# Rescheduling the operand splits of the FFN down projection and the final accumulator additions into x, on the scalar and vector engines

A Trainium2 kernel in raw Bass, reviewed for correctness before it was run.

## The reference

~~~python
import jax, jax.numpy as jnp
from jax import lax
import numpy as np
D_MODEL = 1024
BATCH = 1
SEQ = 1024
DEPTH = 2
DEC_BATCH = 8
DEC_SEQ = 1
PAST_LEN = 4096
PAGE_SIZE = 128
HEAD_DIM = 64
A_WIDTH = D_MODEL // 2
CONV_W = 3
B_HEADS = (D_MODEL // 2) // HEAD_DIM
B_KV_HEADS = 2
SWA_WINDOW = 128
C_WIDTH = D_MODEL // 2
POOL_WINDOWS = (2, 4, 8, 16)
POOL_GROUPS = len(POOL_WINDOWS)
POOL_GC = C_WIDTH // POOL_GROUPS
POOL_PAD = max(POOL_WINDOWS) - 1
D_HEADS = (D_MODEL // 2) // HEAD_DIM
DIL_PATTERNS = ((128, 1), (512, 4), (2048, 16))
DIL_MAX_WINDOW = max(w for w, _ in DIL_PATTERNS)
MEM_LEN = 256
CA_HEADS = 4
CA_HEAD_DIM = D_MODEL // CA_HEADS
FFN_HIDDEN = -(-8 * D_MODEL // (3 * 256)) * 256
N_EVEN = (DEPTH + 1) // 2
N_ODD = DEPTH // 2
EVEN_IN = 3 * A_WIDTH + (B_HEADS + 2 * B_KV_HEADS) * HEAD_DIM
EVEN_SPLITS = (A_WIDTH, 2 * A_WIDTH, 3 * A_WIDTH, 3 * A_WIDTH + B_HEADS * HEAD_DIM,
               3 * A_WIDTH + (B_HEADS + B_KV_HEADS) * HEAD_DIM)
EVEN_MIX = A_WIDTH + B_HEADS * HEAD_DIM
ODD_IN = C_WIDTH + 3 * D_HEADS * HEAD_DIM
ODD_SPLITS = (C_WIDTH, C_WIDTH + D_HEADS * HEAD_DIM, C_WIDTH + 2 * D_HEADS * HEAD_DIM)
ODD_MIX = C_WIDTH + D_HEADS * HEAD_DIM
RMS_EPS = 1e-6
NEG_INF = -1e30
kernel_name = "hybrid_conv_swa_pool_dilated_decoder_step"
def rms_norm(x, g):
    xf = x.astype(jnp.float32)
    y = xf * lax.rsqrt(jnp.mean(xf * xf, axis=-1, keepdims=True) + RMS_EPS)
    return (y * g.astype(jnp.float32)).astype(x.dtype)
def attend(q, k, v, mask):
    *lead, tq, h, dh = q.shape
    hk = k.shape[-2]
    qg = q.reshape(*lead, tq, hk, h // hk, dh)
    s = jnp.einsum("...qhgd,...khd->...hgqk", qg, k, preferred_element_type=jnp.float32) * (dh ** -0.5)
    s = jnp.where(mask[..., None, None, :, :], s, NEG_INF)
    lse = jax.nn.logsumexp(s, axis=-1)
    p = jnp.exp(s - lse[..., None]).astype(v.dtype)
    o = jnp.einsum("...hgqk,...khd->...qhgd", p, v).reshape(*lead, tq, h, dh)
    lse = jnp.swapaxes(lse.reshape(*lead, h, tq), -1, -2)
    return o, lse
def band_attn(q, k, v, window):
    bn, L, h, dh = q.shape
    blk = window
    nb = -(-L // blk)
    pad = nb * blk - L
    qb = jnp.pad(q, ((0, 0), (0, pad), (0, 0), (0, 0))).reshape(bn, nb, blk, h, dh)
    def key_blocks(a):
        a = jnp.pad(a, ((0, 0), (blk, pad), (0, 0), (0, 0))).reshape(bn, nb + 1, blk, a.shape[2], dh)
        return jnp.concatenate([a[:, :-1], a[:, 1:]], axis=2)
    kb, vb = key_blocks(k), key_blocks(v)
    ki = jnp.arange(2 * blk)
    delta = (jnp.arange(blk)[:, None] + blk) - ki[None, :]
    kabs = (jnp.arange(nb)[:, None, None] - 1) * blk + ki[None, None, :]
    mask = (delta >= 0)[None] & (delta <= window)[None] & (kabs >= 0)
    o, lse = attend(qb, kb, vb, mask)
    return o.reshape(bn, nb * blk, h, dh)[:, :L], lse.reshape(bn, nb * blk, h)[:, :L]
def apply_sinks(o, lse, sinks):
    gate = jax.nn.sigmoid(lse - sinks.astype(jnp.float32))
    return (o * gate[..., None]).astype(o.dtype)
def combine_branches(outs, lses):
    wts = jax.nn.softmax(jnp.stack(lses), axis=0)
    y = sum(wts[i][..., None] * outs[i] for i in range(len(outs)))
    return y.astype(outs[0].dtype)
def dilated_prompt(q, k, v):
    bn, L, h, dh = q.shape
    outs, lses = [], []
    for w, d in DIL_PATTERNS:
        def sub(a):
            return a.reshape(bn, L // d, d, a.shape[2], dh).transpose(0, 2, 1, 3, 4).reshape(bn * d, L // d, a.shape[2], dh)
        o, lse = band_attn(sub(q), sub(k), sub(v), w // d)
        outs.append(o.reshape(bn, d, L // d, h, dh).transpose(0, 2, 1, 3, 4).reshape(bn, L, h, dh))
        lses.append(lse.reshape(bn, d, L // d, h).transpose(0, 2, 1, 3).reshape(bn, L, h))
    return combine_branches(outs, lses)
def dilated_sample(q, k_buf, v_buf, k, v):
    bn, t, h, dh = q.shape
    nbuf = k_buf.shape[1]
    kc = jnp.concatenate([k_buf, k], axis=1)
    vc = jnp.concatenate([v_buf, v], axis=1)
    qpos = PAST_LEN + jnp.arange(t)
    outs, lses = [], []
    for w, d in DIL_PATTERNS:
        kpos = qpos[:, None] - d * jnp.arange(w // d + 1)[None, :]
        idx = jnp.clip(kpos - (PAST_LEN - nbuf), 0, nbuf + t - 1)
        o, lse = attend(q[:, :, None], kc[:, idx], vc[:, idx], (kpos >= 0)[:, None, :])
        outs.append(o[:, :, 0])
        lses.append(lse[:, :, 0])
    return combine_branches(outs, lses)
def short_conv(upad, w):
    L = upad.shape[1] - (CONV_W - 1)
    return sum(w[i] * upad[:, i:i + L] for i in range(CONV_W))
def pool_mix(upad, u, pos, pool_w, pool_scale):
    bn, L, c = u.shape
    cs = jnp.pad(jnp.cumsum(upad.astype(jnp.float32), axis=1), ((0, 0), (1, 0), (0, 0)))
    top = cs[:, POOL_PAD + 1:]
    means = []
    for g, w in enumerate(POOL_WINDOWS):
        sl = slice(g * POOL_GC, (g + 1) * POOL_GC)
        win_sum = top[:, :, sl] - cs[:, POOL_PAD + 1 - w:POOL_PAD + 1 - w + L, sl]
        cnt = jnp.minimum(pos + 1, w).astype(jnp.float32)[:, None]
        means.append(win_sum / cnt)
    dlt = (jnp.concatenate(means, axis=-1) - u.astype(jnp.float32)).astype(u.dtype)
    y = jnp.einsum("blgc,gcd->blgd", dlt.reshape(bn, L, POOL_GROUPS, POOL_GC), pool_w)
    return y.reshape(bn, L, c) * pool_scale
def even_mixer_prompt(h, w_in, conv_w, sinks, w_out):
    bn, L, _ = h.shape
    bg, cg, xa, q, k, v = jnp.split(h @ w_in, EVEN_SPLITS, axis=-1)
    u = cg * xa
    upad = jnp.concatenate([jnp.zeros((bn, CONV_W - 1, A_WIDTH), u.dtype), u], axis=1)
    ya = bg * short_conv(upad, conv_w)
    q = q.reshape(bn, L, B_HEADS, HEAD_DIM)
    k = k.reshape(bn, L, B_KV_HEADS, HEAD_DIM)
    v = v.reshape(bn, L, B_KV_HEADS, HEAD_DIM)
    o, lse = band_attn(q, k, v, SWA_WINDOW)
    yb = apply_sinks(o, lse, sinks)
    out = jnp.concatenate([ya, yb.reshape(bn, L, -1)], axis=-1) @ w_out
    keep = min(SWA_WINDOW, L)
    return out, u[:, L - (CONV_W - 1):], k[:, L - keep:], v[:, L - keep:]
def even_mixer_sample(h, conv_buf, k_buf, v_buf, w_in, conv_w, sinks, w_out):
    bn, t, _ = h.shape
    bg, cg, xa, q, k, v = jnp.split(h @ w_in, EVEN_SPLITS, axis=-1)
    upad = jnp.concatenate([conv_buf, cg * xa], axis=1)
    ya = bg * short_conv(upad, conv_w)
    q = q.reshape(bn, t, B_HEADS, HEAD_DIM)
    k = k.reshape(bn, t, B_KV_HEADS, HEAD_DIM)
    v = v.reshape(bn, t, B_KV_HEADS, HEAD_DIM)
    nbuf = k_buf.shape[1]
    kc = jnp.concatenate([k_buf, k], axis=1)
    vc = jnp.concatenate([v_buf, v], axis=1)
    qpos = PAST_LEN + jnp.arange(t)
    kpos = PAST_LEN - nbuf + jnp.arange(nbuf + t)
    delta = qpos[:, None] - kpos[None, :]
    o, lse = attend(q, kc, vc, (delta >= 0) & (delta <= SWA_WINDOW))
    yb = apply_sinks(o, lse, sinks)
    out = jnp.concatenate([ya, yb.reshape(bn, t, -1)], axis=-1) @ w_out
    return out, upad[:, -(CONV_W - 1):], k, v
def odd_mixer_prompt(h, w_in, pool_w, pool_scale, w_out):
    bn, L, _ = h.shape
    uc, q, k, v = jnp.split(h @ w_in, ODD_SPLITS, axis=-1)
    upad = jnp.concatenate([jnp.zeros((bn, POOL_PAD, C_WIDTH), uc.dtype), uc], axis=1)
    yc = pool_mix(upad, uc, jnp.arange(L), pool_w, pool_scale)
    q = q.reshape(bn, L, D_HEADS, HEAD_DIM)
    k = k.reshape(bn, L, D_HEADS, HEAD_DIM)
    v = v.reshape(bn, L, D_HEADS, HEAD_DIM)
    yd = dilated_prompt(q, k, v)
    out = jnp.concatenate([yc, yd.reshape(bn, L, -1)], axis=-1) @ w_out
    keep = min(DIL_MAX_WINDOW, L)
    return out, uc[:, L - POOL_PAD:], k[:, L - keep:], v[:, L - keep:]
def odd_mixer_sample(h, pool_buf, k_buf, v_buf, w_in, pool_w, pool_scale, w_out):
    bn, t, _ = h.shape
    uc, q, k, v = jnp.split(h @ w_in, ODD_SPLITS, axis=-1)
    upad = jnp.concatenate([pool_buf, uc], axis=1)
    yc = pool_mix(upad, uc, PAST_LEN + jnp.arange(t), pool_w, pool_scale)
    q = q.reshape(bn, t, D_HEADS, HEAD_DIM)
    k = k.reshape(bn, t, D_HEADS, HEAD_DIM)
    v = v.reshape(bn, t, D_HEADS, HEAD_DIM)
    yd = dilated_sample(q, k_buf, v_buf, k, v)
    out = jnp.concatenate([yc, yd.reshape(bn, t, -1)], axis=-1) @ w_out
    return out, upad[:, -POOL_PAD:], k, v
def memory_kv(mem, g, w_kv):
    bn, m, _ = mem.shape
    mk, mv = jnp.split(rms_norm(mem, g) @ w_kv, 2, axis=-1)
    return mk.reshape(bn, m, CA_HEADS, CA_HEAD_DIM), mv.reshape(bn, m, CA_HEADS, CA_HEAD_DIM)
def cross_attn(h, mk, mv, w_q, w_o):
    bn, L, _ = h.shape
    q = (h @ w_q).reshape(bn, L, CA_HEADS, CA_HEAD_DIM)
    o, _ = attend(q, mk, mv, jnp.ones((L, mk.shape[1]), dtype=bool))
    return o.reshape(bn, L, -1) @ w_o
def swiglu(h, w_in, w_out):
    g, u = jnp.split(h @ w_in, 2, axis=-1)
    return (jax.nn.silu(g) * u) @ w_out
def setup_inputs(seed: int = 0) -> dict:
    key = jax.random.key(seed)
    ks = iter(jax.random.split(key, 40))
    def nrm(shape, scale=1.0):
        return scale * jax.random.normal(next(ks), shape, jnp.float32)
    swa_keep = min(SWA_WINDOW, PAST_LEN)
    dil_keep = min(DIL_MAX_WINDOW, PAST_LEN)
    return {
        "x_prompt": nrm((BATCH, SEQ, D_MODEL)),
        "x_sample": nrm((DEC_BATCH, DEC_SEQ, D_MODEL)),
        "mem_prompt": nrm((BATCH, MEM_LEN, D_MODEL)),
        "cache_conv": nrm((N_EVEN, DEC_BATCH, CONV_W - 1, A_WIDTH)),
        "cache_swa_k": nrm((N_EVEN, DEC_BATCH, swa_keep, B_KV_HEADS, HEAD_DIM)),
        "cache_swa_v": nrm((N_EVEN, DEC_BATCH, swa_keep, B_KV_HEADS, HEAD_DIM)),
        "state_pool": nrm((N_ODD, DEC_BATCH, POOL_PAD, C_WIDTH)),
        "cache_dil_k": nrm((N_ODD, DEC_BATCH, dil_keep, D_HEADS, HEAD_DIM)),
        "cache_dil_v": nrm((N_ODD, DEC_BATCH, dil_keep, D_HEADS, HEAD_DIM)),
        "cache_mem_k": nrm((DEPTH, DEC_BATCH, MEM_LEN, CA_HEADS, CA_HEAD_DIM)),
        "cache_mem_v": nrm((DEPTH, DEC_BATCH, MEM_LEN, CA_HEADS, CA_HEAD_DIM)),
        "norm_mix": 1.0 + nrm((DEPTH, D_MODEL), 0.05),
        "norm_ca": 1.0 + nrm((DEPTH, D_MODEL), 0.05),
        "norm_mem": 1.0 + nrm((DEPTH, D_MODEL), 0.05),
        "norm_ffn": 1.0 + nrm((DEPTH, D_MODEL), 0.05),
        "norm_final": 1.0 + nrm((D_MODEL,), 0.05),
        "w_in_even": nrm((N_EVEN, D_MODEL, EVEN_IN), D_MODEL ** -0.5),
        "conv_w": nrm((N_EVEN, CONV_W, A_WIDTH), CONV_W ** -0.5),
        "sinks": nrm((N_EVEN, B_HEADS), 0.5),
        "w_out_even": nrm((N_EVEN, EVEN_MIX, D_MODEL), EVEN_MIX ** -0.5),
        "w_in_odd": nrm((N_ODD, D_MODEL, ODD_IN), D_MODEL ** -0.5),
        "pool_w": nrm((N_ODD, POOL_GROUPS, POOL_GC, POOL_GC), POOL_GC ** -0.5),
        "pool_scale": 1.0 + nrm((N_ODD, C_WIDTH), 0.1),
        "w_out_odd": nrm((N_ODD, ODD_MIX, D_MODEL), ODD_MIX ** -0.5),
        "w_ca_q": nrm((DEPTH, D_MODEL, CA_HEADS * CA_HEAD_DIM), D_MODEL ** -0.5),
        "w_ca_kv": nrm((DEPTH, D_MODEL, 2 * CA_HEADS * CA_HEAD_DIM), D_MODEL ** -0.5),
        "w_ca_o": nrm((DEPTH, CA_HEADS * CA_HEAD_DIM, D_MODEL), (CA_HEADS * CA_HEAD_DIM) ** -0.5),
        "w_ffn_in": nrm((DEPTH, D_MODEL, 2 * FFN_HIDDEN), D_MODEL ** -0.5),
        "w_ffn_out": nrm((DEPTH, FFN_HIDDEN, D_MODEL), FFN_HIDDEN ** -0.5),
    }
def reference(x_prompt, x_sample, mem_prompt, cache_conv, cache_swa_k, cache_swa_v, state_pool,
              cache_dil_k, cache_dil_v, cache_mem_k, cache_mem_v, norm_mix, norm_ca, norm_mem,
              norm_ffn, norm_final, w_in_even, conv_w, sinks, w_out_even, w_in_odd, pool_w,
              pool_scale, w_out_odd, w_ca_q, w_ca_kv, w_ca_o, w_ffn_in, w_ffn_out):
    xp, xs = x_prompt, x_sample
    conv_p, swak_p, swav_p, pool_p, dilk_p, dilv_p, memk_p, memv_p = [], [], [], [], [], [], [], []
    conv_s, swak_s, swav_s, pool_s, dilk_s, dilv_s = [], [], [], [], [], []
    for l in range(DEPTH):
        hp = rms_norm(xp, norm_mix[l])
        hs = rms_norm(xs, norm_mix[l])
        if l % 2 == 0:
            e = l // 2
            op, cp, kp, vp = even_mixer_prompt(hp, w_in_even[e], conv_w[e], sinks[e], w_out_even[e])
            os_, cs_, ks_, vs_ = even_mixer_sample(hs, cache_conv[e], cache_swa_k[e], cache_swa_v[e],
                                                  w_in_even[e], conv_w[e], sinks[e], w_out_even[e])
            conv_p.append(cp); swak_p.append(kp); swav_p.append(vp)
            conv_s.append(cs_); swak_s.append(ks_); swav_s.append(vs_)
        else:
            o = l // 2
            op, cp, kp, vp = odd_mixer_prompt(hp, w_in_odd[o], pool_w[o], pool_scale[o], w_out_odd[o])
            os_, cs_, ks_, vs_ = odd_mixer_sample(hs, state_pool[o], cache_dil_k[o], cache_dil_v[o],
                                                 w_in_odd[o], pool_w[o], pool_scale[o], w_out_odd[o])
            pool_p.append(cp); dilk_p.append(kp); dilv_p.append(vp)
            pool_s.append(cs_); dilk_s.append(ks_); dilv_s.append(vs_)
        xp = xp + op
        xs = xs + os_
        mk, mv = memory_kv(mem_prompt, norm_mem[l], w_ca_kv[l])
        memk_p.append(mk); memv_p.append(mv)
        xp = xp + cross_attn(rms_norm(xp, norm_ca[l]), mk, mv, w_ca_q[l], w_ca_o[l])
        xs = xs + cross_attn(rms_norm(xs, norm_ca[l]), cache_mem_k[l], cache_mem_v[l], w_ca_q[l], w_ca_o[l])
        xp = xp + swiglu(rms_norm(xp, norm_ffn[l]), w_ffn_in[l], w_ffn_out[l])
        xs = xs + swiglu(rms_norm(xs, norm_ffn[l]), w_ffn_in[l], w_ffn_out[l])
    y_prompt = rms_norm(xp, norm_final)
    y_sample = rms_norm(xs, norm_final)
    return (y_prompt, y_sample,
            jnp.stack(conv_p), jnp.stack(swak_p), jnp.stack(swav_p),
            jnp.stack(pool_p), jnp.stack(dilk_p), jnp.stack(dilv_p),
            jnp.stack(memk_p), jnp.stack(memv_p),
            jnp.stack(conv_s), jnp.stack(swak_s), jnp.stack(swav_s),
            jnp.stack(pool_s), jnp.stack(dilk_s), jnp.stack(dilv_s))
_drawn_inputs = setup_inputs
def setup_inputs(seed=0):
    import zlib
    import numpy as np
    out = dict(_drawn_inputs(seed))
    spreads = {}
    factors = {'norm_ca': 8.0, 'sinks': 8.0}
    for name, (base, spread) in spreads.items():
        noise = np.random.default_rng([zlib.crc32(name.encode()), seed]).standard_normal(out[name].shape)
        drawn = base * np.exp(spread * noise) if base else spread * noise
        out[name] = __import__('jax').numpy.asarray(drawn.astype(out[name].dtype))
    for name, factor in factors.items():
        out[name] = (out[name] * factor).astype(out[name].dtype)
    return out
~~~

## The kernel before

This version passed the check below.

Parts that the change does not touch are left out, as marked.

~~~python
from contextlib import ExitStack
import numpy as np
import concourse.bass as bass
from concourse import mybir
F32 = mybir.dt.float32
F32R = mybir.dt.float32r
ALU = mybir.AluOpType
ACT = mybir.ActivationFunctionType
AX_X = mybir.AxisListType.X
P = 128
D = 1024
SEQ = 1024
BATCH_S = 8
TOK = SEQ + BATCH_S
CH = D // P
TILE = TOK // 3
TILES = [(0, TILE), (TILE, 2 * TILE), (2 * TILE, TOK)]
MEM = 256
FFN = 2816
FFN_STEPS = FFN // 256
HALF = TOK // 2
PART = HALF // 2
HEAD = 64
PAIRS = 4
CA_HEADS = 4
CONV_W = 3
POOL_WINDOWS = (2, 4, 8, 16)
POOL_PAD = 15
EPS = 1e-6
NEG = -1e30
DILATIONS = ((128, 1), (512, 4), (2048, 16))
QB = SEQ // P
GAINS = ["mix0", "mix1", "ca0", "ca1", "mem0", "mem1", "ffn0", "ffn1", "final"]
STASH = 22
JOBS = {"swa": [(qb, (0, 1)) for qb in reversed(range(QB))],
        "mem": [(qb, (0,)) for qb in range(QB)]}
STRIDE = {"swa": 256, "mem": 256}
RING = {"swa": 3, "mem": 2}
PIECES = [(qb, 4 * part, min(4, qb + 1 - 4 * part), part == 0, 4 * part + 4 > qb)
          for qb in reversed(range(QB)) for part in range(1 + qb // 4)]
SAMPLE_S = 8
SCORE_ORDER = list(range(SAMPLE_S)) + ["sample"] + list(range(SAMPLE_S, len(PIECES)))
HALVES = [2 if piece[2] > 2 else 1 for piece in PIECES] + [1]
# ... lines 44 to 49 left out
CLOSING = [k for k, piece in enumerate(PIECES) if piece[4]]
BIAS_ORDER = [k for k in SCORE_ORDER if k == "sample" or PIECES[k][4]]
DIL_KEY = {5: [("S", 0)]}
DIL_FILL = {1: [("S", 1)],
# ... lines 54 to 58 left out
DIL_DRAIN = {0: [("T", 10), ("V", 9)], 1: [("T", 11), ("V", 10)], 2: [("V", 11), ("T", "sample")], 3: [("V", "sample")],
             4: [("R", "sample")]}
PRODUCTS = ("B11", "T2", "B21", "T3", "T1", "T4", "B22")
PAIR_BANKS = [(7, 0), (3, 4), (7, 0), (3, 4), (5, 6), (3, 4), (5, 6)]
OPENING = (0, 1, 4)
EARLY = ("T2", "T3", "T1", "T4")
FREED_FIRST = [(kp, name, part) for kp, name in ((2, "B11"), (3, "B11"), (2, "B21"), (3, "B21"), (3, "T2")) for part in ("hi", "lo")]
FREED_LAST = [(kp, name, part) for kp, name in ((3, "T3"), (3, "T1"), (3, "T4"), (2, "B22"), (3, "B22")) for part in ("hi", "lo")]
LO_ORDER = [(kp, name) for kp in (0, 1) for name in PRODUCTS] + [
    (2, "T2"), (2, "B11"), (2, "B21"), (3, "B11"), (3, "B21"), (3, "T2"), (2, "T1"), (3, "T1"), (2, "T3"), (3, "T3"),
    (2, "B22"), (3, "B22"), (2, "T4"), (3, "T4")]
FIRST_ORDER = (0, 2, 1, 4, 3, 6, 5)
FIRST_BANKS = {0: (7, 0), 2: (1, 2), 1: (3, 4), 4: (5, 6), 3: (3, 4), 6: (7, 0), 5: (3, 4)}
FIRST_SLOT = {0: 0, 2: 1, 1: 2, 4: 3, 3: 0, 5: 1, 6: 2}
FIRST_OPENING = (0, 2, 1, 4, 6)
FIRST_STEPS = [(0, 0), (2, 0), (0, 1), (2, 1), (1, 0), (4, 0), (1, 1), (4, 1), (3, 0), (3, 1), (6, 0), (6, 1), (5, 0), (5, 1)]
FIRST_READS = (0, 1, 2, 3, 4, 6, 5)
FIRST_CASTS = (1, 4, 3, 5, 6)
MADE = 36
GROUPS = (FFN_STEPS - 1) // 2
DOWN_BANKS = (((0, 1), (2, 7)), ((3, 4), (5, 6)))
DOWN_SPLITS = [(name, kp) for name in PRODUCTS for kp in (0, 1)]
HID_SLOT = {"B11": 0, "B12": 1, "B21": 2, "B22": 3}
T_SLOT = {"T1": 0, "T2": 1, "T3": 2, "T4": 3}
HID_STORES = 16 * (2 * (FFN_STEPS - 1) + 1)
AHEAD_SLOTS = {4: 2, 5: 1, 6: 1, 7: 2, 8: 1, 9: 1, 10: 2, 11: 1, 12: 1, 13: 2}
def down_banks(u, b):
    return DOWN_BANKS[(b % 2) ^ u]
def closing(k):
    return next(c for c in CLOSING if c >= k)
def tile_plan(name):
    three = lambda who: [(b, who) for b in range(3)]
    if name == "kv0":
        return [(b, "dve") for b in (0, 1, 2, 6, 7, 0)]
    if name == "att0":
        return [(b, "dve") for b in (0, 1)] * 6
    if name.startswith("out") or name.startswith("caout"):
        return three("dve") * 2
    if name.startswith("crosspre"):
        return [(2, "dve")]
    if name.startswith("cross"):
        return [(b, "dve") for b in (0, 1, 2, 0, 1, 2, 0, 1, 2, 2)][:9 if name.endswith("_3") else 10]
    pair = [(b, "dve") for banks in PAIR_BANKS for b in banks]
    if name.startswith("ffnpre"):
        return [(b, "dve") for product in FIRST_ORDER for b in FIRST_BANKS[product]]
    if name.startswith("ffnend"):
        return three("dve") * 8
    if name.startswith("ffnlast"):
# ... lines 107 to 121 left out
PER_TILE = {"squared": 1, "added": 1, "hi_ready": 1, "lo_ready": 1}
PER_NORM = {"zeroed": 1, "summed": 3, "rooted": 3, "rsqrted": 3}
MEM_NORM = {"mem_squared": 2, "mem_added": 3, "mem_summed": 1, "mem_rooted": 1, "mem_rsqrted": 1, "mem_hi": 2, "mem_lo": 2}
def phases():
    out = []
    tiles = lambda n, events=PER_TILE: {e: n * k for e, k in events.items()}
    out.append(("into_mix0", 1, 0, tiles(3 * CH) | {"added": 9}))
    for l in range(2):
        out.append((f"norm_mix{l}", 1, 0, PER_NORM))
# ... lines 131 to 151 left out
        out.append((f"casplit{l}", 1, 0, {"hi_ready": 12, "lo_ready": 12}))
        out.append((f"caout{l}", 4, 2, {"squared": 6, "added": 6}))
        out.append((f"norm_ffn{l}", 1, 0, {"zeroed": 1, "summed": 1, "rooted": 1, "root_scaled": 2, "rsqrted": 3, "col_inverted": 1,
                                           "diagonal": 3, "spread_out": 3, "rs_squared": 1, "rs_kept": 1, "doubled": 2, "t_made": MADE, "combo_hi": len(LO_ORDER),
# ... lines 156 to 161 left out
        out.append((f"ffnlast{l}", 1, 2, paired(1) | {"hid_done": 3}))
        out.append((f"ffndown{l}", GROUPS, 4, paired(2) | {"y_hi": 14, "y_lo": 14}))
        out.append((f"ffnend{l}", 1, 2, {"hid_hi": 4, "hid_lo": 4, "acc_added": 12}))
        if l == 0:
            out.append(("into_mix1", 1, 0, tiles(3 * CH) | {"added": 9}))
        else:
            out.append(("into_final", 1, 0, {"squared": 3 * CH, "added": 3 * (CH - 1)}))
    out.append(("norm_final", 1, 0, PER_NORM | {"answered": 6, "diagonal": 3, "spread_out": 3}))
    for i, (name, turns, units, events) in enumerate(out):
# ... lines 171 to 178 left out
PHASES = phases()
CREDIT = {"unit_split": 2, "unit_started": 1, "freed_dve": 4, "peaked": 1, "exped": 1,
          "turned": 1, "mixed_out": 1, "added": 2}
N_UNITS = sum(turns * units for _, turns, units, _ in PHASES)
def at(event, phase, turn=0, k=0):
    base = CREDIT.get(event, 0)
    for name, turns, _, events in PHASES:
        per = events.get(event, 0)
        if name == phase:
            return turn * per + (base + k)
        base += turns * per
    raise KeyError(phase)
SOONER = [(t, q) for t in range(3) for q in range(3)]
LATER = [(t, 3) for t in range(3)]
# ... lines 193 to 201 left out
OTHER_RING = {"pool1": (-2, -1, 0, -2, -2), "att1pre": (-4, -3, -2), "att1_0": (-4, -3, -2)}
def bank_wait(phase, turn, p):
    plan = tile_plan(phase)
    if p < len(OTHER_RING.get(phase, ())):
        return "freed_dve", at("freed_dve", phase) + OTHER_RING[phase][p]
    bank = plan[p][0]
# ... lines 208 to 225 left out
SAMPLE_AT = {"swa": 1, "mem": 0}
# ... lines 227 to 245 left out
FILL_TILES = 9
WOVEN = {}
# ... lines 248 to 267 left out
KV_STORES = 16 * 13
ATT0_LOADS = 16 * 5
DVE_BASE = 1
CONV_STEPS = 6
DVE_PER_TURN = CONV_STEPS
CROSS_STEP = [DVE_BASE + PAIRS * DVE_PER_TURN + 1]
POOL_STEP = CROSS_STEP[0]
ATT1_STEP = POOL_STEP + 2 + sum(g + 5 for g in range(len(POOL_WINDOWS)))
CROSS_STEP.append(ATT1_STEP + 1)
def program(nc, dram):
    ctx = ExitStack()
    with ctx:
# ... lines 280 to 375 left out
        hid_spill = nc.dram_tensor("hid_spill", (FFN_STEPS, P, 4, HALF), F32, kind="Internal").ap()
        t_spill = nc.dram_tensor("t_spill", (FFN_STEPS - 1, P, 4, HALF), F32, kind="Internal").ap()
# ... lines 378 to 398 left out
        lin3 = ctx.enter_context(nc.psum_tensor("linear", [P, 4 * 512], F32))
        lin = [lin3[:, 512 * i:512 * i + 512] for i in range(3)]
        ps_s = ctx.enter_context(nc.psum_tensor("ps_scores", [P, 1024], F32))
        ps_t = ctx.enter_context(nc.psum_tensor("ps_turned", [P, 1024], F32))
# ... lines 403 to 413 left out
        sem = {n: ctx.enter_context(nc.semaphore(n)) for n in names}
        gate_sem = {n: ctx.enter_context(nc.semaphore(f"passed_{n}")) for n in ("pe", "act", "dve", "pool")}
        dve_step = ctx.enter_context(nc.semaphore("dve_step"))
        landed = [ctx.enter_context(nc.semaphore(f"unit_landed{i}")) for i in range(2)]
        loads = {n: ctx.enter_context(nc.semaphore(f"load_{n}")) for n in
                 ("x00", "x01", "x1", "x2", "gains", "consts", "att0", "pool1", "att1", "mem0", "mem1", "k_slot", "v_slot", "mask1")}
        consts_set = ctx.enter_context(nc.semaphore("consts_set"))
        stored = {n: ctx.enter_context(nc.semaphore(f"stored_{n}")) for n in ("k", "v", "u", "y", "past", "hid")}
        y_landed = [[ctx.enter_context(nc.semaphore(f"landed_y{n}_{name}")) for name in PRODUCTS] for n in range(2)]
        hid_landed = ctx.enter_context(nc.semaphore("landed_hid"))
# ... lines 424 to 426 left out
        INTO = {}
# ... lines 428 to 430 left out
        TILE_COLUMNS = [(t, j, o, min(P, b - o), 2 * t + j if j < 2 else 6 + t)
                        for t, (a, b) in enumerate(TILES) for j, o in enumerate(range(a, b, P))]
        @block.sync
        def _(sp):
# ... lines 435 to 437 left out
            def pairs_in(start, end):
                with sp.Fori(0, end - start) as i:
                    for s in range(2):
                        sp.wait_ge(sem["unit_split"], 2 * i + (2 * start + s + 1))
                        unit_in(2 * i + (2 * start + s), s, w_raw[:, s, :])
            def pair_in(i, first, buf):
                sp.wait_ge(sem["unit_split"], 2 * i + (2 * first + 1))
                unit_in(2 * i + 2 * first, 0, w_raw[:, 0, :])
                unit_in(2 * i + (2 * first + 1), 1, buf)
# ... lines 447 to 465 left out
        def _(pool):
# ... lines 467 to 471 left out
            pool.sem_inc(stored["hid"], 16)
            def high(out, src):
                pool.tensor_scalar(out, src, 1.0, 0.0, ALU.mult, ALU.add).then_inc(sem["hi_split"], 1)
            def low(out, src, hi, event):
                return pool.tensor_tensor(out, src, hi.bitcast(F32), ALU.subtract).then_inc(sem[event], 1)
            def plain(ahead, started, his, product=None):
# ... lines 478 to 579 left out
            for t, (a, b) in enumerate(TILES):
                for n in range(1, CH):
                    pool.wait_ge(sem["squared"], at("squared", "into_final", 0, CH * t + n + 1))
                    if n > 1:
                        pool.wait_ge(sem["added"], at("added", "into_final", 0, (CH - 1) * t + n - 1))
                    pool.sem_inc(gate_sem["pool"], 1)
                    pool.tensor_tensor(rs[:, a:b], sq_all[:, 0, a:b] if n == 1 else rs[:, a:b], sq_all[:, n, a:b], ALU.add
                                       ).then_inc(sem["added"], 1)
        @block.tensor
        def _(pe):
            def past_waits():
                pe.sem_inc(gate_sem["pe"], 1)
            def sums(t, value, banks=sum_banks):
                a, b = TILES[t]
                pe.wait_ge(sem["added"], value)
                pe.matmul(banks[t][:, 0:b - a], ones[:], rs[:, a:b], start=True, stop=True).then_inc(sem["summed"], 1)
            def sums_after(phase):
# ... lines 597 to 616 left out
            def begin(phase, t, chunks, hi, lo, slot, u=0):
# ... lines 618 to 626 left out
                for k in chunks:
# ... lines 628 to 632 left out
                    for j, (w, x_) in enumerate(((w_hi, hi), (w_hi, lo), (w_lo, hi))):
                        mm = pe.matmul(bank[:, 0:b - a], w[:, slot, c], x_[:, k, a:b], start=(k == 0 and j == 0), stop=False)
                        if t == 0 and u == 0 and k == 0 and j == 0:
                            mm.then_inc(sem["unit_started"], 1)
            def unit(phase, turn, u, p, tiles, hi, lo, ready=None, after=None, slot=None, pause=None, begun=()):
                pe.wait_ge(sem["half_split"], at("half_split", phase, turn, u + 1))
                for t, (a, b) in enumerate(tiles):
# ... lines 640 to 875 left out
            def ffn(l):
                def first_pair(ph, source):
                    norm = f"norm_ffn{l}"
                    def bank_free(b, t):
# ... lines 880 to 884 left out
                        elif b == 4:
                            pe.wait_ge(sem["added"], at("added", source, 3, 4))
                        elif b in (3, 6, 5):
                            pe.wait_ge(sem["freed_dve"], done + 2 * FIRST_READS.index({3: 1, 6: 0, 5: 3}[b]) + t + 1)
# ... lines 889 to 960 left out
                def down_pair(g, u):
                    ph, y = f"ffndown{l}", y_split[g % 2]
                    for b, name in enumerate(PRODUCTS):
                        pe.wait_ge(sem["block_split"], at("block_split", ph, g, 7 * u + b + 1))
                        for m in range(2):
# ... lines 966 to 981 left out
                            mm.then_inc(sem["tile_done"], 1)
                def chunk(ph, p, u, n, t, first, second):
                    a, b = TILES[t]
                    if p < 3:
# ... lines 986 to 1005 left out
                def column_sums(t):
                    pe.wait_ge(sem["added"], at("added", "into_final", 0, (CH - 1) * (t + 1)))
                    a, b = TILES[t]
                    for j, o in enumerate(range(a, b, P)):
# ... lines 1010 to 1226 left out
        def _(act):
# ... lines 1228 to 1239 left out
            def follow(source, turn, k, n, a, b, sq=None, banks=sq_banks):
# ... lines 1241 to 1243 left out
                if sq is None:
                    act.wait_ge(sem["added"], at("added", source, turn, k - 1))
                past_waits()
                act.activation(banks[k % 2][:, 0:b - a] if sq is None else sq, flat(xs), ACT.Square
# ... lines 1248 to 1347 left out
            def cross(l):
# ... lines 1349 to 1385 left out
                split(f"casplit{l}", mixc, g_hi, LATER)
                def high(kp, *names):
                    for name in names:
                        copy(combination("hi", kp, name), combination("val", kp, name)).then_inc(sem["combo_hi"], 1)
# ... lines 1390 to 1396 left out
                for i in range(4):
                    for p in range(4 if i == 3 else 6):
                        square(i, p)
                        if i and p == 1:
                            made(8 * i)
                            high(i - 1, *(("T2",) if i == 3 else PRODUCTS))
                made(26)
                high(2, "B11")
                high(2, "B21")
                made(28)
                high(3, "B11")
                high(3, "B21")
                square(3, 4)
                first_cast(l, 1)
# ... lines 1411 to 1413 left out
                made(33)
                high(3, "T2")
                high(2, "T1")
                copy(combination("hi", 3, "T1"), hid_val[:, 1, 0:HALF]).then_inc(sem["combo_hi"], 1)
                first_cast(l, 3)
                high(2, "T3")
                made(35)
                high(3, "T3")
                first_cast(l, 5)
                made(36)
                high(2, "B22")
                high(3, "B22")
                high(2, "T4")
                high(3, "T4")
                act.activation(inv[:, 0:1], eps[:, 0:1], ACT.Sqrt)
                act.wait_ge(sem["summed"], at("summed", f"norm_ffn{l}", 0, 1))
# ... lines 1430 to 1454 left out
            def ffn(l):
                quarters = [(0, slice(0, HALF)), (1, slice(HALF, TOK)), (1, slice(0, HALF)), (0, slice(HALF, TOK))]
                def gates(ph, i, p, first, ahead, order=quarters):
                    for n, (c, half) in enumerate(order):
                        if n in ahead:
                            ahead[n]()
                        if n == 0 and first is None:
                            act.wait_ge(sem["freed_dve"], at("freed_dve", ph, i, p + 6))
                        else:
                            act.wait_ge(sem["gate_ready"], at("gate_ready", ph, i, n + (first or 0)))
                        act.activation(gate[:, c, half], gate[:, c, half], ACT.Silu).then_inc(sem["gated"], 1)
                def store(ph, i, step, event, buf, to, n):
                    act.wait_ge(sem[event], at(event, ph, i, n))
                    past_waits()
                    act.dma_start(to[bass.ds(step, 1)].rearrange("a p s n -> p (a s n)"), buf).then_inc(stored["hid"], 16)
                def hid_high(n):
                    c, half = quarters[n]
                    copy(hid_hi[:, c, half], hid_last[:, c, half]).then_inc(sem["hid_hi"], 1)
                def load(g, n):
                    name = PRODUCTS[n]
                    spill, s = (hid_spill, HID_SLOT[name]) if name in HID_SLOT else (t_spill, T_SLOT[name])
                    act.dma_start(y_val[g % 2][:, :, 1, n, :], spill[2 * g:2 * g + 2, :, s, :].rearrange("a p n -> p a n")
                                  ).then_inc(y_landed[g % 2][n], 16)
                def down_started(g, n):
                    act.wait_ge(sem["product_started"], at("product_started", f"ffndown{l}", g, n))
                def high(g, k):
                    name, kp = DOWN_SPLITS[k]
                    n = PRODUCTS.index(name)
                    if kp == 0:
                        act.wait_ge(y_landed[g % 2][n], 16 * ((GROUPS + 1 - g % 2) // 2 * l + g // 2 + 1))
                    copy(y_split[g % 2][:, kp, 0, n, :], y_val[g % 2][:, kp, 1, n, :]).then_inc(sem["y_hi"], 1)
                def down(g):
                    ph = f"ffndown{l}"
                    done = 14 if g == GROUPS - 1 else 0
                    for s in range(14):
                        u, b = divmod(s, 7)
                        down_started(g, s + 1)
                        if s == 0:
                            if g == 0:
                                load(0, 6)
                            elif g + 1 < GROUPS:
                                load(g + 1, 6)
                            else:
                                act.dma_start(hid_last[:, :, :].rearrange("p c n -> p (c n)"),
                                              hid_spill[FFN_STEPS - 1].rearrange("p s n -> p (s n)")).then_inc(hid_landed, 16)
                        if u and b and g + 2 < GROUPS:
                            load(g + 2, b - 1)
                        for b_ in {0: (2, 3), 1: (4,), 2: (5,), 3: (6,)}.get(b, ()):
                            cast(b_, ph, g, u, u)
                        if b > 4 and (u == 0 or g < GROUPS - 1):
                            cast(b - 5, ph, g, u + 1, u + 1)
                        if g == 0 and s < 3:
                            high(0, 8 + 2 * s)
                            high(0, 9 + 2 * s)
                        if g == 0 and s < 4:
                            for n in range(2 * s, min(2 * s + 2, 7)):
                                load(1, n)
                        if g == 0 and s == 6:
                            store(f"ffnlast{l}", 0, FFN_STEPS - 1, "hid_done", flat(hid_out[:, :, :]), hid_spill, 3)
                        if g == GROUPS - 1 and 3 <= s < 7:
                            if s == 3:
                                act.wait_ge(hid_landed, 16 * l + 16)
                            hid_high(s - 3)
                        for _ in range(0 if done == 14 else AHEAD_SLOTS.get(s, 0) if g == 0 else 1):
                            high(g + 1, done)
                            done += 1
                    assert done == 14
                sums_for = (None, 2, None, 3, 1, None, 4)
                def cast(b, ph, i, m, raw, later=0):
                    if b == 0:
                        act.wait_ge(landed[0], 16 * pairs_ahead(ph, i) + (16 * raw + 16))
                    if sums_for[b]:
                        act.wait_ge(sem["w_summed"], at("w_summed", ph, i, 4 * m + sums_for[b]))
                    act.wait_ge(sem["product_started"], at("product_started", ph, i, 7 * m + (b - 1 if b < 3 else b - 2) + later))
                    past_waits()
                    block = block_of[b]
                    if b in (3, 5) and m == (ph == f"ffndown{l}"):
                        block = w_more[:, 0:512] if b == 3 else w_more[:, 512:1024]
                    copy(w_hi[:, b % 4 // 2, 512 * (b % 2):512 * (b % 2) + 512], block).then_inc(sem["hi_cast"], 1)
                def next_cast(b, later=0):
                    cast(b, f"ffn{l}", 0, 0, 0, later)
                pre = f"ffnpre{l}"
                first_roots(l, lambda: next_cast(0))
                gates(pre, 0, 0, 1, {3: lambda: next_cast(1, later=1)}, [quarters[n] for n in (0, 1, 3, 2)])
                with act.Fori(0, FFN_STEPS - 1) as i:
                    ph = f"ffn{l}"
                    for b in (2, 3, 4, 5, 6):
                        cast(b, ph, i, 0, 0)
# ... lines 1543 to 1556 left out
                def last_highs(n):
                    high(0, 2 * n)
                    high(0, 2 * n + 1)
                for b in (2, 3, 4):
                    cast(b, ph, 0, 0, 0)
# ... lines 1562 to 1575 left out
                last_highs(3)
                for g in range(GROUPS):
                    down(g)
                ph = f"ffnend{l}"
                act.wait_ge(sem["tile_done"], at("tile_done", ph))
                def added(t, n):
                    act.wait_ge(sem["freed_dve"], at("freed_dve", ph, 0, CH * t + n + 1))
                def square_of(t, n):
                    act.activation(sq_all[:, n, slice(*TILES[t])], x[:, n, slice(*TILES[t])], ACT.Square).then_inc(sem["squared"], 1)
                if l == 0:
# ... lines 1586 to 1591 left out
                    for t in range(3):
                        for n in range(CH):
                            added(t, n)
                            past_waits()
                            high_of(t, n)
# ... lines 1597 to 1616 left out
                for t in range(3):
                    for n in range(CH):
                        added(t, n)
                        past_waits()
                        square_of(t, n)
# ... lines 1622 to 1804 left out
        def _(dve):
# ... lines 1806 to 1812 left out
            def add_square(source, turn, k, a, b, sq=None, order=None, chain=3, banks=sq_banks):
                o = k if order is None else order
                if not isinstance(turn, int) or turn or o >= chain:
                    dve.wait_ge(sem["added"], at("added", source, turn, o - chain + 1))
                dve.wait_ge(sem["squared"], at("squared", source, turn, k + 1))
                past_waits()
                dve.tensor_tensor(rs[:, a:b], banks[k % 2][:, 0:b - a] if sq is None else sq, rs[:, a:b], ALU.add
                                  ).then_inc(sem["added"], 1)
            def low_part(source, turn, k, n, a, b):
                g, hi, lo = INTO[source]
# ... lines 1823 to 1972 left out
            def combine(l):
# ... lines 1974 to 1984 left out
                def join(kp, name, one, op, two):
                    count[0] += 1
                    dve.tensor_tensor(combination("val", kp, name), combination("val", kp, one), combination("val", kp, two), op
                                      ).then_inc(sem["t_made"], 1)
                def low(kp, name, src=None):
                    assert LO_ORDER[lows[0]] == (kp, name)
                    lows[0] += 1
# ... lines 1992 to 2091 left out
                square(3, 5)
                dve.wait_ge(sem["added"], at("added", source, 3, 6))
                dve.wait_ge(sem["rs_squared"], at("rs_squared", ph, 0, 1))
                for half in (FIRST, SECOND):
# ... lines 2096 to 2121 left out
                scaled(3, 3, 5)
                assert count[0] == MADE and lows[0] == len(LO_ORDER)
            FIRST, SECOND = slice(0, HALF), slice(HALF, TOK)
            QUARTERS = [(0, FIRST), (1, SECOND), (1, FIRST), (0, SECOND)]
            FIRST_QUARTERS = [QUARTERS[n] for n in (0, 1, 3, 2)]
            def read(ph, i, p, b, saved, out, factor, op):
                for t in range(2):
                    tokens = slice(PART * t, PART * t + PART)
                    q = p + 2 * b + t
                    if saved is not None:
                        dve.wait_ge(sem["freed_dve"], at("freed_dve", ph, i, p + 2 * saved + t + 1))
                    dve.wait_ge(sem["tile_done"], at("tile_done", ph, i, q + 1))
                    bank = lin[PAIR_BANKS[b][t]][:, 0:PART]
                    if factor is None:
                        op_ = dve.tensor_copy(out[:, tokens], bank)
                    else:
# ... lines 2138 to 2161 left out
            def first_read(l, b):
# ... lines 2163 to 2166 left out
                for t in range(2):
# ... lines 2168 to 2172 left out
                    if b == 4:
                        read_before(1)
                        dve.tensor_tensor(s6[:, tokens], bank, s6[:, tokens], ALU.add).then_inc(sem["doubled"], 1)
                    if made_by is not None:
                        read_before(made_by)
                    if b == 6:
                        dve.wait_ge(sem["doubled"], at("doubled", f"norm_ffn{l}", 0, t + 1))
                    if one is None:
                        op = dve.tensor_copy(out[:, tokens], bank)
                    else:
# ... lines 2183 to 2197 left out
            def regate(ph, i, n, order=QUARTERS):
                c, half = order[n]
                dve.wait_ge(sem["gated"], at("gated", ph, i, n + 1))
                dve.tensor_tensor(gate[:, c, half], gate[:, c, half], rs[:, half], ALU.mult).then_inc(sem["regated"], 1)
            def hid_low(ph, n):
                c, half = QUARTERS[n]
                dve.wait_ge(sem["hid_hi"], at("hid_hi", ph, 0, n + 1))
                dve.tensor_tensor(hid_lo[:, c, half], hid_last[:, c, half], hid_hi[:, c, half].bitcast(F32), ALU.subtract
                                  ).then_inc(sem["hid_lo"], 1)
            def ffn(l):
# ... lines 2208 to 2213 left out
                with dve.Fori(0, FFN_STEPS - 1) as i:
# ... lines 2215 to 2225 left out
                    join("T2", made("T3"), b11, ALU.add)
                    gate_read(ph, i, 14, 1)
                    dve.wait_ge(sem["joined"], at("joined", ph, i, 3))
                    join("T4", b21, made("T2"), ALU.subtract)
                    for b in (2, 3, 4):
                        gate_read(ph, i, 14, b)
                    regate(ph, i, 0)
                    gate_read(ph, i, 14, 5)
                    regate(ph, i, 1)
                    gate_read(ph, i, 14, 6)
                down_ph = f"ffndown{l}"
                def low(g, k):
                    name, kp = DOWN_SPLITS[k]
                    n = PRODUCTS.index(name)
                    dve.wait_ge(sem["y_hi"], at("y_hi", down_ph, g, k + 1))
                    dve.tensor_tensor(y_split[g % 2][:, kp, 1, n, :], y_val[g % 2][:, kp, 1, n, :],
                                      y_split[g % 2][:, kp, 0, n, :].bitcast(F32), ALU.subtract).then_inc(sem["y_lo"], 1)
                for b in range(7):
                    up_read(f"ffnlast{l}", 0, b, HID_STORES + HID_STORES * l)
                    if b < 2:
                        late_regate(f"ffnlast{l}", 0, b)
                    if 3 <= b < 6:
                        low(0, 2 * b - 6)
                        low(0, 2 * b - 5)
                added = {}
                def halves(ap):
                    return ap.rearrange("p (t n) -> p t n", t=2)
                def x_part(u, m, which):
                    return x[:, 2 * (2 * u + m) + int(which[0]) - 1, (FIRST, SECOND)[int(which[1]) - 1]]
                def add_acc(u, m, which, after):
                    if after is not None:
                        dve.wait_ge(sem["freed_dve"], at("freed_dve", down_ph, GROUPS - 1, 14 * u + 2 * after + m + 1))
                    part = x_part(u, m, which)
                    dve.tensor_tensor(part, acc[:, 2 * u + m, :], part, ALU.add).then_inc(sem["acc_added"], 1)
                    added[u, m, which] = len(added) + 1
                def down_read(g, u, b, m):
                    dve.wait_ge(sem["tile_done"], at("tile_done", down_ph, g, 14 * u + 2 * b + m + 1))
                    if b == 4:
                        dve.wait_ge(sem["freed_dve"], at("freed_dve", down_ph, g, 14 * u + 6 + m + 1))
                    which = (None, "12", "11", "22", "22", "21", "12")[b]
                    if (u, m, which) in added:
                        dve.wait_ge(sem["acc_added"], at("acc_added", f"ffnend{l}", 0, added[u, m, which]))
                    bank = bank_pair[down_banks(u, b)[m]].rearrange("p (t n) -> p t n", t=2)[:, :, 0:PART]
                    out = halves(acc[:, 2 * u + m, :] if b == 0 else x_part(u, m, which))
                    if b == 0 and g == 0:
                        op = dve.tensor_copy(out, bank)
                    else:
                        op = dve.tensor_tensor(out, bank, out, ALU.add)
                    op.then_inc(sem["freed_dve"], 1)
                dve.wait_ge(sem["hid_done"], at("hid_done", f"ffnlast{l}", 0, 3))
                for g in range(GROUPS):
                    done = 0
                    for s in range(14):
                        u, b = divmod(s, 7)
                        for m in range(2):
                            down_read(g, u, b, m)
                        if g == 0 and s < 4:
                            low(0, 6 + 2 * s)
                            low(0, 7 + 2 * s)
                        if g < GROUPS - 1:
                            for _ in range(AHEAD_SLOTS.get(s, 0) if g == 0 else 1):
                                low(g + 1, done)
                                done += 1
                            continue
                        if 4 <= s < 8:
                            hid_low(f"ffnend{l}", s - 4)
                        for m in range(2):
                            if b == 2:
                                add_acc(u, m, "12", 1)
                            if b == 3:
                                add_acc(u, m, "21", None)
                            if b == 5:
                                add_acc(u, m, "22", 4)
                ph = f"ffnend{l}"
                dve.wait_ge(sem["acc_added"], at("acc_added", ph, 0, 12))
                def add_chunk(k):
                    xs = x[:, k % CH, slice(*TILES[k // CH])]
                    dve.wait_ge(sem["tile_done"], at("tile_done", ph, 0, k + 1))
                    dve.tensor_tensor(xs, lin[tile_plan(ph)[k][0]][:, 0:TILE], xs, ALU.add).then_inc(sem["freed_dve"], 1)
                dve.memset(ones[:], 1.0).then_inc(sem["zeroed"], 1)
                if l == 0:
                    def low(k):
                        low_part("into_mix1", 0, k, slice(k % CH, k % CH + 1), *TILES[k // CH])
                    done = 0
                    for k in range(3 * CH):
                        add_chunk(k)
                        if k >= 4 and k % 4 < 3:
                            low(done)
                            done += 1
                    for k in range(done, 2 * CH):
                        low(k)
                    total_of_tile(0, "into_mix1", sq_all)
                    for k in range(2 * CH, 3 * CH):
                        low(k)
                    total_of_tile(1, "into_mix1", sq_all)
                    return
                for k in range(3 * CH):
                    add_chunk(k)
# ... lines 2324 to 2331 left out
            def total_of_tile(t, source, sq):
                a, b = TILES[t]
                dve.wait_ge(sem["squared"], at("squared", source, 0, CH * (t + 1)))
                for step_, n in enumerate((4, 2, 1)):
                    if step_:
                        dve.wait_ge(sem["added"], at("added", source, 0, 3 * t + step_))
                    past_waits()
                    dve.tensor_tensor(sq[:, 0:n, a:b] if n > 1 else rs[:, a:b], sq[:, 0:n, a:b] if n > 1 else sq[:, 0, a:b],
                                      sq[:, n:2 * n, a:b] if n > 1 else sq[:, 1, a:b], ALU.add).then_inc(sem["added"], 1)
            def inverse_columns(t):
                dve.wait_ge(sem["rooted"], at("rooted", "norm_final", 0, t + 1))
# ... lines 2343 to 2384 left out
            with dve.Fori(0, PAIRS) as i:
# ... lines 2386 to 2398 left out
                for position in range(2 * FILL_TILES + 1):
# ... lines 2400 to 2415 left out
                    elif position % 2 == 0 and f >= 6:
                        empty("att0", i, 9 + t, flat(mix0[:, bass.ds(i, 1), a:b]), conv_t[:, a:b])
                    for what, job in WOVEN.get(position, ()):
                        if what == "S":
                            bias_of(job)
# ... lines 2421 to 2468 left out
            for g, w in enumerate(POOL_WINDOWS):
# ... lines 2470 to 2472 left out
                for t, (a, b) in enumerate(TILES):
                    if g == 0:
                        inverse_tile("norm_mix1", t)
                    if g == 0 and t == 0:
                        total_of_tile(2, "into_mix1", sq_all)
                        dve.wait_ge(sem["added"], at("added", "into_mix1", 0, 9))
                        chained(dve.memset(pool_u[:, 0:POOL_PAD], 0.0))
                    empty("pool1", 0, 3 * g + t, pool_u[:, POOL_PAD + a:POOL_PAD + b], rs[:, a:b])
# ... lines 2481 to 2719 left out
OUTS = {"y": (P, CH, TOK), "conv_past": (BATCH_S, 512), "pool_past": (BATCH_S, 14, 512), "swa_k_out": (P, P + BATCH_S),
        "swa_v_out": (P, P + BATCH_S), "conv_out": (PAIRS, P, 10), "pool_out": (4, P, 23), "dil_k_out": (PAIRS, P, TOK),
        "dil_v_out": (PAIRS, P, TOK), "mem_k": (2, CA_HEADS, P, 2, MEM), "mem_v": (2, CA_HEADS, P, 2, MEM)}
def kernel(**inputs):
# ... lines 2724 to 2727 left out
    dram = {n: nc.dram_tensor(f"in_{n}", a.shape, F32, kind="ExternalInput").ap() for n, a in arrays.items()}
    dram |= {n: nc.dram_tensor(f"out_{n}", s, F32, kind="ExternalOutput").ap() for n, s in OUTS.items()}
# ... lines 2730 to 2747 left out
~~~

## The change

The down projection splits each group's seven operands into high and low parts one group ahead. The change keeps ten of the fourteen splits ahead and does the last four in the group's own first four steps, one per step, so the per-step load on the scalar and vector engines is even and the `AHEAD_SLOTS` table goes away. The twelve additions of the shared first product (`acc`) into x leave the middle of the last group and run after each half's reads are complete. The last four of them are spread among the first chunks of the closing partial step, which touch other columns.

~~~diff
--- before.py
+++ after.py
@@ -80,9 +80,9 @@
 DOWN_SPLITS = [(name, kp) for name in PRODUCTS for kp in (0, 1)]
 HID_SLOT = {"B11": 0, "B12": 1, "B21": 2, "B22": 3}
 T_SLOT = {"T1": 0, "T2": 1, "T3": 2, "T4": 3}
 HID_STORES = 16 * (2 * (FFN_STEPS - 1) + 1)
-AHEAD_SLOTS = {4: 2, 5: 1, 6: 1, 7: 2, 8: 1, 9: 1, 10: 2, 11: 1, 12: 1, 13: 2}
+OWN_SPLITS = 4
 def down_banks(u, b):
     return DOWN_BANKS[(b % 2) ^ u]
 def closing(k):
     return next(c for c in CLOSING if c >= k)
@@ -1484,9 +1484,8 @@
                         act.wait_ge(y_landed[g % 2][n], 16 * ((GROUPS + 1 - g % 2) // 2 * l + g // 2 + 1))
                     copy(y_split[g % 2][:, kp, 0, n, :], y_val[g % 2][:, kp, 1, n, :]).then_inc(sem["y_hi"], 1)
                 def down(g):
                     ph = f"ffndown{l}"
-                    done = 14 if g == GROUPS - 1 else 0
                     for s in range(14):
                         u, b = divmod(s, 7)
                         down_started(g, s + 1)
                         if s == 0:
@@ -1514,12 +1513,12 @@
                         if g == GROUPS - 1 and 3 <= s < 7:
                             if s == 3:
                                 act.wait_ge(hid_landed, 16 * l + 16)
                             hid_high(s - 3)
-                        for _ in range(0 if done == 14 else AHEAD_SLOTS.get(s, 0) if g == 0 else 1):
-                            high(g + 1, done)
-                            done += 1
-                    assert done == 14
+                        if s >= OWN_SPLITS and g < GROUPS - 1:
+                            high(g + 1, s - OWN_SPLITS)
+                        elif s < OWN_SPLITS and g:
+                            high(g, 14 - OWN_SPLITS + s)
                 sums_for = (None, 2, None, 3, 1, None, 4)
                 def cast(b, ph, i, m, raw, later=0):
                     if b == 0:
                         act.wait_ge(landed[0], 16 * pairs_ahead(ph, i) + (16 * raw + 16))
@@ -2243,63 +2242,59 @@
                 for b in range(7):
                     up_read(f"ffnlast{l}", 0, b, HID_STORES + HID_STORES * l)
                     if b < 2:
                         late_regate(f"ffnlast{l}", 0, b)
-                    if 3 <= b < 6:
-                        low(0, 2 * b - 6)
-                        low(0, 2 * b - 5)
-                added = {}
+                    if b in (3, 4, 6):
+                        first = {3: 0, 4: 2, 6: 4}[b]
+                        low(0, first)
+                        low(0, first + 1)
                 def halves(ap):
                     return ap.rearrange("p (t n) -> p t n", t=2)
                 def x_part(u, m, which):
                     return x[:, 2 * (2 * u + m) + int(which[0]) - 1, (FIRST, SECOND)[int(which[1]) - 1]]
-                def add_acc(u, m, which, after):
-                    if after is not None:
-                        dve.wait_ge(sem["freed_dve"], at("freed_dve", down_ph, GROUPS - 1, 14 * u + 2 * after + m + 1))
+                def add_acc(u, m, which):
+                    dve.wait_ge(sem["freed_dve"], at("freed_dve", down_ph, GROUPS - 1, 14 * u + 14))
                     part = x_part(u, m, which)
                     dve.tensor_tensor(part, acc[:, 2 * u + m, :], part, ALU.add).then_inc(sem["acc_added"], 1)
-                    added[u, m, which] = len(added) + 1
                 def down_read(g, u, b, m):
                     dve.wait_ge(sem["tile_done"], at("tile_done", down_ph, g, 14 * u + 2 * b + m + 1))
                     if b == 4:
                         dve.wait_ge(sem["freed_dve"], at("freed_dve", down_ph, g, 14 * u + 6 + m + 1))
                     which = (None, "12", "11", "22", "22", "21", "12")[b]
-                    if (u, m, which) in added:
-                        dve.wait_ge(sem["acc_added"], at("acc_added", f"ffnend{l}", 0, added[u, m, which]))
                     bank = bank_pair[down_banks(u, b)[m]].rearrange("p (t n) -> p t n", t=2)[:, :, 0:PART]
                     out = halves(acc[:, 2 * u + m, :] if b == 0 else x_part(u, m, which))
                     if b == 0 and g == 0:
                         op = dve.tensor_copy(out, bank)
                     else:
                         op = dve.tensor_tensor(out, bank, out, ALU.add)
                     op.then_inc(sem["freed_dve"], 1)
+                late = [(0, m, which) for which in ("12", "21", "22") for m in range(2)] + [
+                    (1, m, which) for which in ("21", "12", "22") for m in range(2)]
                 dve.wait_ge(sem["hid_done"], at("hid_done", f"ffnlast{l}", 0, 3))
                 for g in range(GROUPS):
-                    done = 0
                     for s in range(14):
                         u, b = divmod(s, 7)
                         for m in range(2):
                             down_read(g, u, b, m)
                         if g == 0 and s < 4:
                             low(0, 6 + 2 * s)
                             low(0, 7 + 2 * s)
-                        if g < GROUPS - 1:
-                            for _ in range(AHEAD_SLOTS.get(s, 0) if g == 0 else 1):
-                                low(g + 1, done)
-                                done += 1
-                            continue
-                        if 4 <= s < 8:
-                            hid_low(f"ffnend{l}", s - 4)
-                        for m in range(2):
-                            if b == 2:
-                                add_acc(u, m, "12", 1)
-                            if b == 3:
-                                add_acc(u, m, "21", None)
-                            if b == 5:
-                                add_acc(u, m, "22", 4)
+                        elif s < OWN_SPLITS:
+                            low(g, 14 - OWN_SPLITS + s)
+                        elif g < GROUPS - 1:
+                            low(g + 1, s - OWN_SPLITS)
+                        if g == GROUPS - 1 and 3 <= s < 7:
+                            hid_low(f"ffnend{l}", s - 3)
+                        if g == GROUPS - 1 and s >= 7:
+                            add_acc(*late[s - 7])
                 ph = f"ffnend{l}"
-                dve.wait_ge(sem["acc_added"], at("acc_added", ph, 0, 12))
+                add_acc(*late[7])
+                dve.wait_ge(sem["acc_added"], at("acc_added", ph, 0, 8))
                 def add_chunk(k):
+                    if 1 <= k < 5:
+                        add_acc(*late[7 + k])
+                    if k == CH:
+                        dve.wait_ge(sem["acc_added"], at("acc_added", ph, 0, 12))
                     xs = x[:, k % CH, slice(*TILES[k // CH])]
                     dve.wait_ge(sem["tile_done"], at("tile_done", ph, 0, k + 1))
                     dve.tensor_tensor(xs, lin[tile_plan(ph)[k][0]][:, 0:TILE], xs, ALU.add).then_inc(sem["freed_dve"], 1)
                 dve.memset(ones[:], 1.0).then_inc(sem["zeroed"], 1)
~~~

## The check

The check is the build for the chip, then a run in the instruction-level simulator with its race detector on. The run must end, and the outputs must be finite and agree with the reference within bounds. The ways it can end:

A. it passes
B. a data race: two accesses to the same memory (SBUF, PSUM or DRAM) that nothing orders, a PSUM bank conflict among them
C. a semaphore race: a wait that different increments can meet, or an increment or clear that is not ordered with a wait and can change what the wait sees
D. deadlock or hang: instructions wait on each other for ever, whether the build finds the cycle, the simulator stops, or the run times out
E. NaN or inf turns up in an output or on the way
F. wrong values: finite, but they differ from the reference by more than the check allows
G. a read of memory that was never written or still holds another tile's data, or an access out of bounds
H. the build refuses the kernel: no space, an operand or instruction that the hardware rules do not allow, or a check of the builder such as low-precision accumulation
I. the chip stops the program with an error

## The review, before the run

**Split order and counts.** `y_hi` is incremented only by the scalar engine, and its waits assume order k = 0..13 within each group.
- Group 0 ends at k = 13 from `high(0, 9 + 2 * s)` with s < 3.
- Steps 4..13 of group g then give `high(g + 1, s - OWN_SPLITS)`, k = 0..9. Steps 0..3 of the next group give `high(g, 14 - OWN_SPLITS + s)`, k = 10..13.
- That is 14 per group and 70 in all. Group 4 runs only its own four, and group 0 skips the `and g` branch.
- The vector engine's `low` follows the same order: 0..5 in ffnlast, 6..13 in `g == 0 and s < 4`, then 0..9 and 10..13.

**Deadline at the PE.** Product 5 needs k = 10, 11, made at steps 0 and 1. Product 6 needs 12, 13, made at steps 2 and 3. Both engines do split k in the same step number, after product s has started or been read, so no cycle appears if the PE waits per product. Those PE lines are not shown. Group 0 already makes k = 6..13 inside its own steps, so a wait for all 14 at group start would have hung the earlier version, at least there.

**y buffers.**
- Every split now happens no earlier than before, so only later overwriters matter.
- `load(g + 2, b - 1)` runs at steps 8..13, behind `down_started(g, s + 1)`. The PE has by then consumed product b - 1, hence its low part.
- `load(g + 1, 6)` comes at step 0 of the next group, after all products of the old one.
- `y_landed` stays unambiguous. `high(g, 10)` waits at step 0 and `load(g + 2, 5)` is issued at step 13. `high(g, 12)` waits at step 2 and its slot reloads a group later.

**hid_low.** It moves to steps 3..6, the scalar engine's own `hid_high` steps, and still waits `hid_hi`. At step 3 the scalar engine does `hid_high(0)` and then `high(4, 13)`. The vector engine does `low(4, 13)` and then `hid_low(0)`. Neither scalar operation waits for the vector engine.

**add_acc.**
- `late` holds 6 + 6 entries: each (u, m) gets "12", "21" and "22" once, as before.
- u = 0 entries run at steps 7..12 behind `14 * u + 14` = 14 reads.
- `late[6]` runs at step 13, after both reads of product 6 have been issued, and waits for 28. It cannot block on later work.
- Dropping the old `added` wait is sound because all twelve additions now follow every `down_read` of their half.

**x against add_chunk.**
- Tile 0 is columns 0..343, inside FIRST (0..515), where the only acc addition is "21". All four "21" entries lie in `late[0..7]`, covered by the wait for 8.
- `late[8..11]` touch chunks 4..7, columns 516..1031. They run at k = 1..4, disjoint from tile 0.
- Tile 1 (344..687) crosses the half, and `if k == CH` waits for 12 first.
- The scalar engine reads x for tile 0 only after `freed_dve` of that chunk, so it sees finished values.

**PSUM.** The order of `down_read` is unchanged and the moved work is in SBUF, so the bank handover through `freed_dve` and `tile_done` is as before.

**Numerics.** Only the order of a few fp32 additions changes.

**Least trust: the storage of `acc`.** Formerly every read of acc finished before `add_chunk(0)`. Now `acc[:, 2]` and `acc[:, 3]` are still read at k = 1..4, while the scalar engine may already run `square_of(0, n)` or `high_of(0, n)`, or a prefetch for layer 1 may start. If `sq_all`, the next high/low buffers or a prefetched buffer shared those bytes, this would be a race. The allocation is left out. By size, `sq_all` plus one high and one low buffer is 3 × 33,024 bytes. The two y buffers less `hid_hi` and `hid_lo` come to the same 99,072, which suggests those outputs reuse the y area and acc sits elsewhere.

Chances: A 77%, B 10%, C 2%, D 5%, E 1%, F 3%, G 1%, H 1%, I 0%.

Forecast: A

## The result

The version passed the check. It also gave the right result on a Trainium2 chip.

## Why

No failed try or run with a part left out is shown. The pass and the chip run decide that the version holds. The reasons below come from the printed lines, and each slip named is not run.

**Split order.** `y_hi` counts the splits of a group in the order k = 0..13, and `low` waits `at("y_hi", down_ph, g, k + 1)`.
- For g ≥ 1 the scalar engine makes k = 0..9 with `high(g + 1, s - OWN_SPLITS)` at steps 4..13 of the group before. It makes k = 10..13 with `high(g, 14 - OWN_SPLITS + s)` at steps 0..3 of the group itself.
- The vector engine follows the same order, so every count stands for the split its wait means.
- Group 0 makes its own splits elsewhere. On the scalar engine `and g` keeps it out of the second branch. On the vector engine `if g == 0 and s < 4` comes ahead of the `elif`.
- Without `and g`, group 0 would make k = 10..13 a second time. `y_hi` would then run ahead of what later waits stand for.

**Deadline of the late splits.** The vector engine makes `low(g, 10 + s)` after `down_read` of product s. That read waits `tile_done`, so the split must feed a later product.
- The four splits made at steps 0..3 feed products 5, 5, 6 and 6.
- With seven splits of its own, k = 13 would come after the read of product 6, which needs it. If the PE waits for `y_lo` before that product, `low` would stand behind a wait for a product that waits for `low`, and the two would hang.

**Reuse of y.** Splits of y now happen at the same step as before or later, so the danger is a load that overwrites a value not yet split.
- `load(g + 2, b - 1)` runs at steps 8..13, behind `down_started(g, s + 1)`. By then product b - 1 of the second half has been worked through, and its splits are older still.
- `load(g + 1, 6)` at step 0 comes when group g has started, so group g - 1 is finished.

**The accumulator.** `add_acc` waits for 14 or 28 reads of the last group.
- For u = 0 all 14 reads are issued before step 7.
- For u = 1, `late[6]` at step 13 comes after both reads of product 6 in code order, so it does not wait on later work of its own engine.
- The old `added` wait can go, because no `down_read` of a half follows an addition to that half. During steps 7..12 the additions touch chunks 0..3 and `acc[:, 0:2]`, while the reads touch chunks 4..7 and `acc[:, 2:4]`.

**x in the closing step.** The first eight chunk additions write columns 0..343.
- Of the acc additions only "21" lies in those columns. All four "21" entries are in `late[0..7]`, and `at("acc_added", ph, 0, 8)` waits for them.
- `late[8..11]` write columns 516..1031 of chunks 4, 6, 5 and 7.
- Tile 1 reaches column 687, and the wait for 12 at `k == CH` comes first.
- The list for u = 1 starts with "21", while the list for u = 0 starts with "12". With the u = 0 order, two "21" entries would run at k = 1 and 2, on columns that chunks 5 and 7 of tile 0 add to. No wait on `acc_added` would stand between those writes.

**What stays open.** The PE's waits on `y_lo`, and the storage of `acc`, `hid_hi`, `hid_lo` and the two y buffers, stand in lines left out. The pass shows that they fit this schedule, but not by which line.

## On a chip

A simulator pass leaves open whether each same-engine wait is needed and sufficient on silicon. The Trainium skill's page "VectorE: DVE Perf Modes" reports stale reads between consecutive Vector instructions without a semaphore, and here `freed_dve` stands between the reads and the moved additions, and `acc_added` between those and the closing chunk additions that overlap them. The chip run gave the right result, which covers that run and no other timing.

## The review in hindsight

The forecast was right. Two steps decided it. The first was the enumeration of `late` against columns: "All four "21" entries lie in `late[0..7]`, covered by the wait for 8." The second was the remark that no split of y moves earlier, so only later overwriters of y had to be followed.

The distrust fell on a sensible place, since `acc` is now read during the first closing chunks while the scalar engine may already have moved on. The size sum that answered it, 99,072 bytes on both sides, is only a hint: equal sizes do not fix addresses. The pass settles that place, not the sum.

The PE deadline was left at "if the PE waits per product". The argument that a wait for all fourteen splits would already have hung group 0 was sound for that group, and it was rightly marked as reaching only "at least there". The dependence on the size of `OWN_SPLITS` was not worked out.

## What to carry to other kernels

When work is moved from one group ahead into the group itself, write for each piece the step that makes it and the step that needs it, and check that the maker does not stand behind the consumer's own result. When additions are spread into a later phase, list their rows and columns in issue order, and check that the partial count waited for covers every one that overlaps the next writes. When a wait is dropped, list the accesses it ordered, and for each pair that still depends find the wait that now orders it; on the Vector engine program order alone does not make a read after a write safe.
